# A change to a kernel

A Trainium2 kernel in raw Bass. Each change is traced through the code before it is run; then its result is given, and at the end why.

## The inputs

From the reference program:

~~~python
D_MODEL = 1024
BATCH = 1
SEQ = 512
DEPTH = 1
DEC_BATCH = 1
DEC_SEQ = 32
PAST_LEN = 128
CHUNK = 64
Q_BLOCK = 128
H_A = 8
DH_A = 64
WA = H_A * DH_A
H_B = 8
DK_B = 64
DV_B = 128
QK_B = H_B * DK_B
V_B = H_B * DV_B
CONV_W = 4
CONV_DIM = 2 * QK_B + V_B
N_GROUPS = 4
EXPERTS_PER_GROUP = 8
N_EXPERTS = N_GROUPS * EXPERTS_PER_GROUP
TOP_K = 2
D_EXPERT = 512
MOE_BLOCK = 128
EPS = 1e-6
IN_SPLITS = (WA, WA, WA, H_A, QK_B, QK_B, V_B, H_B, H_B, V_B, D_MODEL, D_MODEL)
D_IN = 3 * WA + H_A + 2 * QK_B + V_B + 2 * H_B + V_B + 2 * D_MODEL
kernel_name = "fox_gdn_hier_moe_streaming_step"
_drawn_inputs = setup_inputs
def setup_inputs(seed: int = 0) -> dict:
    key = jax.random.key(seed)
    ks = jax.random.split(key, 32)
    f32 = jnp.float32
    L = DEPTH
    def nrm(k, shape, scale):
        return jax.random.normal(k, shape, f32) * scale
    def gain(k, shape):
        return 1.0 + 0.05 * jax.random.normal(k, shape, f32)
    dt = jnp.exp(jax.random.uniform(ks[13], (L, H_B), f32, math.log(0.001), math.log(0.1)))
    return {
        "x_prompt": nrm(ks[0], (BATCH, SEQ, D_MODEL), 1.0),
        "x_sample": nrm(ks[1], (DEC_BATCH, DEC_SEQ, D_MODEL), 1.0),
        "cache_fox_k": nrm(ks[2], (L, DEC_BATCH, PAST_LEN, H_A, DH_A), 1.0),
        "cache_fox_v": nrm(ks[3], (L, DEC_BATCH, PAST_LEN, H_A, DH_A), 1.0),
        "cache_fox_logf": jax.nn.log_sigmoid(1.0 + jax.random.normal(ks[4], (L, DEC_BATCH, PAST_LEN, H_A), f32)),
        "state_gdn": nrm(ks[5], (L, DEC_BATCH, H_B, DK_B, DV_B), 0.1),
        "state_gdn_conv": nrm(ks[6], (L, DEC_BATCH, CONV_W - 1, CONV_DIM), 1.0),
        "g_mix": gain(ks[7], (L, D_MODEL)),
        "w_in": nrm(ks[8], (L, D_MODEL, D_IN), D_MODEL ** -0.5),
        "b_f": 1.0 + 0.1 * jax.random.normal(ks[9], (L, H_A), f32),
        "g_qnorm": gain(ks[10], (L, DH_A)),
        "g_knorm": gain(ks[11], (L, DH_A)),
        "w_conv": nrm(ks[12], (L, CONV_W, CONV_DIM), CONV_W ** -0.5),
        "a_log": jnp.log(jax.random.uniform(ks[14], (L, H_B), f32, 1.0, 16.0)),
        "dt_bias": dt + jnp.log(-jnp.expm1(-dt)),
        "g_onorm": gain(ks[15], (L, DV_B)),
        "b_gate": nrm(ks[16], (L, 2 * D_MODEL), 0.1),
        "w_br_a": nrm(ks[17], (L, WA, D_MODEL), WA ** -0.5),
        "w_br_b": nrm(ks[18], (L, V_B, D_MODEL), V_B ** -0.5),
        "w_out": nrm(ks[19], (L, D_MODEL, D_MODEL), D_MODEL ** -0.5),
        "g_ffn": gain(ks[20], (L, D_MODEL)),
        "w_grp": nrm(ks[21], (L, D_MODEL, N_GROUPS), D_MODEL ** -0.5),
        "b_grp": nrm(ks[22], (L, N_GROUPS), 0.01),
        "w_exp": nrm(ks[23], (L, D_MODEL, N_EXPERTS), D_MODEL ** -0.5),
        "b_exp": nrm(ks[24], (L, N_EXPERTS), 0.01),
        "w_e1": nrm(ks[25], (L, N_EXPERTS, D_MODEL, D_EXPERT), D_MODEL ** -0.5),
        "w_e3": nrm(ks[26], (L, N_EXPERTS, D_MODEL, D_EXPERT), D_MODEL ** -0.5),
        "w_e2": nrm(ks[27], (L, N_EXPERTS, D_EXPERT, D_MODEL), D_EXPERT ** -0.5),
    }
def setup_inputs(seed=0):
    import zlib
    import numpy as np
    out = dict(_drawn_inputs(seed))
    spreads = {}
    factors = {'b_grp': 2.777, 'b_exp': 4.275}
    for name, (base, spread) in spreads.items():
        noise = np.random.default_rng([zlib.crc32(name.encode()), seed]).standard_normal(out[name].shape)
        drawn = base * np.exp(spread * noise) if base else spread * noise
        out[name] = __import__('jax').numpy.asarray(drawn.astype(out[name].dtype))
    for name, factor in factors.items():
        out[name] = (out[name] * factor).astype(out[name].dtype)
    return out
~~~

## The kernel

This version passes the check below. Parts that the changes do not touch are left out, as marked.

~~~python
from contextlib import ExitStack
import concourse.bass as bass
from concourse import mybir
DT = mybir.dt
F32, F32R, I32, U32 = DT.float32, DT.float32r, DT.int32, DT.uint32
ALU = mybir.AluOpType
ACT = mybir.ActivationFunctionType
AX = mybir.AxisListType
D = 1024
KD = D // 128
NS, NP = 32, 512
NT = NS + NP
# ... lines 13 to 15 left out
DV = 128
# ... lines 17 to 20 left out
NCC = CONV_CH // 128
NE, GROUPS, PER_GROUP, FE = 32, 4, 8, 512
SLOTS = 64
# ... lines 24 to 31 stand in the diff
NEG = -1e30
PAIR = 32 + H
LOW_HEADS = 4
C_FQ, C_FK, C_FV = 0, WA, 2 * WA
C_LOGF = 3 * WA
C_CONV = C_LOGF + H
# ... lines 38 to 49 left out
        self.sem, self.at, self.made = sem, {n: i + 1 for i, n in enumerate(names)}, 0
# ... lines 51 to 54 left out
    def wait(self, eng, name):
        eng.wait_ge(self.sem, self.at[name])
class Chain:
    def __init__(self, eng, sem, start=0):
        self.eng, self.sem, self.n = eng, sem, start
# ... lines 60 to 63 left out
class Kernel:
    def __init__(self, nc, ins, outs):
        self.nc, self.i, self.o = nc, ins, outs
        self.top = ExitStack()
        self.live, self.at, self.filled = [], {}, {}
    def sb(self, name, shape, dt=F32, ctx=None, high=False):
        size = 4
        for n in shape[1:]:
            size *= n
        size = -(-size // 32) * 32
        low, top = -(-self.nc.sbuf_base // 32) * 32, self.nc.sbuf_top // 32 * 32
        at = top - size if high else low
        for a, b in sorted(self.live, reverse=high):
            if (at >= b) if high else (at + size <= a):
                break
            at = min(at, a - size) if high else max(at, b)
        assert low <= at <= top - size, (name, size, sorted(self.live))
        span = (at, at + size)
        self.live.append(span)
        (ctx or self.top).callback(self.live.remove, span)
        self.at[name] = at
        return self.nc.alloc_sbuf_tensor_at(name, shape, dt, offset=at)
    def over(self, name, shape, dt, of, skip=0):
        return self.nc.alloc_sbuf_tensor_at(name, shape, dt, offset=self.at[of] + skip)
# ... lines 88 to 95 left out
    def sem(self, name, ctx=None):
        s = self.nc.alloc_semaphore(name=name)
        if ctx is None:
            self.stage_sems.append(s)
        return s
# ... lines 101 to 108 left out
    def chain(self, eng, which):
        c = self.chains.get(which)
        if c is None:
            c = self.chains[which] = Chain(eng, self.sem("own_" + which, self.top))
        c.eng = eng
        return c
def build(nc, ins, outs):
    k = Kernel(nc, ins, outs)
    k.chains = {}
# ... lines 118 to 124 stand in the diff
        k.table = nc.dram_tensor("token_rows", [NT, D], F32).ap()
        k.ytok = nc.dram_tensor("choice_rows", [4 * NT, D // 2], F32).ap()
# ... lines 127 to 133 left out
        with ExitStack() as mixer:
# ... lines 135 to 141 left out
            with ExitStack() as k.stream_ctx:
                small = [(0, w_in_cols(k, C_LOGF, H)), (32, w_in_cols(k, C_BETA, H)), (64, w_in_cols(k, C_DECAY, H))]
                columns = [C_CONV + 128 * c for c in range(NCC)] + [C_FQ + 128 * c for c in range(12)] + \
# ... lines 145 to 147 left out
                late = {}
# ... lines 149 to 169 left out
                k.sb("late", [128, 2 * KD * NT + 2 * KD * 512], F32, tail)
# ... lines 171 to 200 left out
    xn = k.sb("nt_xn", [128, 2, D], F32, k.stage)
    g_mix = k.sb("g_mix_rows", [128, D], F32, k.stage)
    junk, rt, rr = k.junk, stat[:, 1], stat[:, 2]
# ... lines 204 to 206 left out
    gain, zeroed = k.sem("nt_gain"), k.sem("nt_zeroed")
    rms = k.sem("nt_rms")
    normed = k.sem("nt_normed")
# ... lines 210 to 349 left out
    ctx = k.mixer
# ... lines 351 to 358 left out
    def __init__(self, k, name, chunks, ctx, emptier=None, sems=None, bank=None, behind=None):
# ... lines 360 to 366 left out
        self.half = k.sem(name + "_half", sems)
        self.bank = bank or (lambda c, h: k.bank[2 * (c % 2) + h])
# ... lines 369 to 374 left out
        before = sum(1 for j in range(c) if self.emptier[j] == self.emptier[c])
# ... lines 376 to 403 left out
    def part(self, pe, c, h, d):
        nk = self.chunks[c][1]
        xhi, xlo = self.k.rows[self.chunks[c][2]]
        if d == 0:
            pe.wait_ge(self.lo, c + 1)
            if self.behind(c) >= 0:
                self.wait_emptied(pe, self.behind(c), h)
        cols = slice(h * HALF, (h + 1) * HALF)
        whi, wlo = self.whi[:, c % OPS, d, :], self.wlo[:, c % RAWS, d, :]
        for n, (w, x) in enumerate(((whi, xhi), (whi, xlo), (wlo, xhi))):
            last = self.k.nc.tensor.matmul(self.bank(c, h)[:, 0:HALF], w, x[:, d, cols],
                                           start=(d == 0 and n == 0), stop=(d == nk - 1 and n == 2))
        if d == nk - 1:
            last.then_inc(self.half, 1)
# ... lines 418 to 427 left out
        self.parts, at = {}, 0
# ... lines 429 to 441 left out
    ctx = k.conv_ctx
# ... lines 443 to 455 left out
        logged, rows, turned, copied = (k.sem("sm_" + n) for n in ("logged", "rows", "turned", "copied"))
# ... lines 457 to 585 left out
        self.squared, self.summed, self.logged, self.rooted, self.scaled = (
            k.sem(f"{name}_{n}") for n in ("squared", "summed", "logged", "rooted", "scaled"))
    def square(self, g, j):
        T, c = self.items[j][0:2]
# ... lines 590 to 636 left out
    R, A, P4 = range(5), range(2), range(4)
# ... lines 638 to 640 left out
    tiles = lambda r: [0] * 4 if r == 0 else [1, 2, 3, 4]
# ... lines 642 to 648 left out
    s_ = k.first_stream
# ... lines 650 to 653 left out
        sb = lambda name, shape, dt=F32: k.sb("g_" + name, shape, dt, ctx)
# ... lines 655 to 660 left out
        S, Sg = sb("states", [128, 2, 4, DV]), sb("state_grown", [128, 4, DV])
# ... lines 662 to 680 left out
        sem = lambda name: k.sem("g_" + name)
# ... lines 682 to 688 left out
        s_out, s_in, s_solved, s_back, s_back_in = (sem("s_" + n) for n in ("out", "in", "solved", "back", "back_in"))
# ... lines 690 to 702 left out
        cleared = mark("cleared", [3, 4])
# ... lines 704 to 707 left out
        V, Ub, O, J = B[0:2], B[2], B[3:5], B[5]
        before, after = lambda t: S[:, (t + 1) % 2], lambda t: S[:, t % 2]
# ... lines 710 to 1134 left out
                def keep(name):
                    for c, h in fill.halves(name):
                        f, i = slice(h * HALF, (h + 1) * HALF), c - c0_ - 8
                        s.wait_ge(s_.half, 2 * c + h + 1)
                        if i >= 2 and h == 0:
                            s.wait_ge(staged[i % 2], 16 * (i // 2))
                        dst = k.fT[:, c - c0_, f] if i < 0 else stage[:, i % 2, f]
                        act(dst, s_.bank(c, h)[:, 0:HALF], ACT.Copy if i < 4 else ACT.Silu).then_inc(s_.emptied_of(c), 1)
                        s_.ahead(s, c, h)
                        if h == 1 and i >= 0:
                            s_.wait_emptied(s, c, 1)
                            s.dma_start(k.vz[i], stage[:, i % 2, :]).then_inc(staged[i % 2], 16)
# ... lines 1147 to 1325 left out
    k.part = k.sb("part", [128, KD, NT], F32, k.mixer, high=True)
# ... lines 1327 to 1334 left out
    nc, ctx = k.nc, k.stage
    s_, fT, vt, kTs = k.first_stream, k.fT, k.vt, k.kTs
    sb = lambda name, shape: k.sb("f1_" + name, shape, F32, ctx)
# ... lines 1338 to 1346 left out
    loaded, tk, tv, kc, vc, past, pastc, rest, restc, v_out, v_in, vp_in, gate, hi = (
        k.sem("f1_" + n) for n in ("loaded", "tk", "tv", "kcopy", "vcopy", "past", "pastc", "rest", "restc", "v_out", "v_in", "vp_in",
                                   "gate", "hi"))
# ... lines 1350 to 1384 left out
            def turn(t, bank, src, turned, copied):
                c0, n = TILES[t]
                if t >= 2:
                    pe.wait_ge(copied, t - 1)
                for c in range(4):
                    last = nc.tensor.transpose(bank[t % 2][0:n, 128 * c:128 * c + 128], src[:, c, c0:c0 + n], k.ident[:])
                last.then_inc(turned, 1)
# ... lines 1392 to 1471 left out
            def keep(name):
                for c, h in fill.halves(name):
                    keep_chunk(c, h)
# ... lines 1475 to 1506 left out
def fox_heads(k):
    nc, ctx = k.nc, k.stage
    s_, fT, vt, vp, kTs = k.first_stream, k.fT, k.vt, k.vp, k.kTs
    A = range(2)
# ... lines 1511 to 1520 left out
    sb = lambda name, shape, dt=F32: k.sb("f_" + name, shape, dt, ctx)
# ... lines 1522 to 1524 left out
    masked, bias, biasc, score, biased, probs, scaled, turned, turnedc, out, outh, outl = (
        k.sem("f_" + n) for n in ("masked", "bias", "biasc", "score", "biased", "probs", "scaled", "turned", "turnedc",
                                  "out", "outh", "outl"))
    low_heads = k.sem("f_low_heads")
    S, T, O, Z = k.bank[2:4], k.bank[4:6], k.bank[6], k.bank[7]
# ... lines 1530 to 1579 left out
            def turn(j):
                p, t = items[j]
                n, nk, blocks = sizes(t)
                pe.wait_ge(scaled, j + 1)
                if j >= 1:
                    pe.wait_ge(turnedc, j)
                for a in A:
                    for i, (m0, mn) in enumerate(blocks):
                        last = nc.tensor.transpose(T[a][0:mn, i * n:i * n + n], pr[0:n, j % 2, a, m0:m0 + mn], k.ident[0:n, 0:n])
                last.then_inc(turned, 1)
# ... lines 1590 to 1669 left out
            def keep(name):
                for c, h in fill.halves(name):
                    if c in GATE_B:
                        b = GATE_B.index(c)
                        if h == 0:
                            s_.wait_emptied(a, BRANCH_B[b - 4], 1)
                        keep_gate(k, a, c, h, k.sgb[:, b % 4, :], 8 + b)
                    s_.ahead(a, c, h)
# ... lines 1678 to 1724 left out
    nc, ctx = k.nc, k.stage
    s_, mp, ms, part = k.first_stream, k.mp, k.ms, k.part
# ... lines 1727 to 1806 left out
        self.turn = {j: n for n, j in enumerate(order + [2 * KD - 2, 2 * KD - 1])}
# ... lines 1808 to 1841 left out
def expert_tensors(k):
    nc, ctx = k.nc, k.experts
# ... lines 1844 to 1850 stand in the diff
        k.w2.append(k.sb(f"e_w2_{s}", [128, FE // 128, D], F32, k.rings))
    s, size = 2, 4 * KD * FE
    k.w1.append(k.over(f"e_w1_{s}", [128, KD, FE], F32, "late", 0))
    k.w3.append(k.over(f"e_w3_{s}", [128, KD, FE], F32, "late", size))
    k.w2.append(k.over(f"e_w2_{s}", [128, FE // 128, D], F32, "late", 2 * size))
# ... lines 1856 to 1862 stand in the diff
    k.nmore = k.sb("more_blocks", [1, 1], I32, ctx)
    k.wt = k.sb("token_weight", [128, 5, 2], F32, ctx)
    keep = lambda name, *dims: k.sb("c_" + name, [128] + list(dims), F32, ctx)
# ... lines 1866 to 1879 stand in the diff
def load_router(k, sp):
    with k.nc.allow_non_contiguous_dma(reason="router columns"):
        for dst, src in ((k.wr[:, :, 0:GROUPS], k.i["w_grp"][0].rearrange("(k p) n -> p k n", p=128)),
                         (k.wr[:, :, 8:], k.i["w_exp"][0].rearrange("(k p) n -> p k n", p=128)),
                         (k.gcol[:], k.i["g_ffn"][0].rearrange("(k p) -> p k", p=128)),
                         (k.br[:, 0:GROUPS], k.i["b_grp"].broadcast_to([128, GROUPS])),
                         (k.br[:, 8:], k.i["b_exp"].broadcast_to([128, NE])),
                         (k.gain[:], k.i["g_ffn"][0].rearrange("(p k) -> p k", k=KD))):
# ... lines 1888 to 1900 left out
def project_and_choose(k):
    nc, o = k.nc, k.out_stream
    V, T = nc.vector, k.early
    xn, xn_s, junk, xT = k.xn, k.xn_s, k.xn_s[:, 0:512], [T(f"xT{m}", 4, 128) for m in range(3)]
    s0, s1, rt, rr = T("sum0", 5), T("sum1", 5), T("root", 5), T("rms", 5)
    iN, sN, token_i = T("iota_i", NE, dt=I32), T("slot_i", 2 * SLOTS, dt=I32), T("token_i", 5, dt=I32)
    gi, gf, pen, em, ei, ef = T("gidx", 8, dt=U32), T("gsel", 1), T("penalty", GROUPS), T("em", NE), T("eidx", 8, dt=U32), T("esel", 2)
# ... lines 1908 to 1917 stand in the diff
    def on_sync(sp):
# ... lines 1919 to 1935 left out
    def on_gpsimd(g):
# ... lines 1937 to 1943 left out
        g.iota(token_i[:, 0:1], pattern=[[0, 1]], base=2 * NP - 2 * NT, channel_multiplier=2).then_inc(made, 1)
        for j in (2 * KD - 2, 2 * KD - 1):
            o.split_lo(g, j)
        for i, t, c0, n in tiles:
            g.wait_ge(k.normed, i + 1)
            if i < 4:
# ... lines 1950 to 1961 stand in the diff
            a.wait_ge(turned, m + 1)
            if m >= 3:
# ... lines 1964 to 1972 stand in the diff
        a.wait_ge(zeroed, 1)
        for i, t, c0, n in tiles:
            a.wait_ge(added0, i + 1)
# ... lines 1976 to 1983 stand in the diff
                move(i, n, 0, TA)
            a.wait_ge(added1, i + 1)
            c(nc.scalar.activation(junk[0:n, :], k.x[0:n, t, 512:], ACT.Square, accum_out=s1[0:n, t:t + 1]))
            nc.scalar.activation(rt[0:n, t:t + 1], s1[0:n, t:t + 1], ACT.Sqrt, bias=s0[0:n, t:t + 1],
                                 scale=1.0 / D).then_inc(rms, 1)
            move(i, n, 1, TB)
            a.wait_ge(inverted, i + 1)
# ... lines 1991 to 1995 left out
    def on_tensor(pe):
        def turn(i, t, n, h, bank):
            if h == 0:
                pe.wait_ge(added0, 5 if i == 0 else i + 1)
            else:
                pe.wait_ge(added1, i + 1)
            if i >= 1:
                pe.wait_ge(moved, 2 * i + h - 1)
            for d in range(4):
                last = nc.tensor.transpose(bank[:, d * n:d * n + n], k.x[0:n, t, 512 * h + 128 * d:512 * h + 128 * d + 128],
                                           k.ident[0:n, 0:n])
            last.then_inc(turned, 1)
# ... lines 2008 to 2017 left out
        def count(i, n):
            pe.wait_ge(chosen, i + 1)
            if i >= 1:
                pe.wait_ge(ranked, i)
                nc.tensor.matmul(C[0:n, 0:NE], k.ones[:, 0:n], run[:, i % 2, :], start=True, stop=False)
            nc.tensor.matmul(C[0:n, 0:NE], k.striu[0:n, 0:n], both[0:n, slot(i), :], start=(i == 0), stop=True).then_inc(counted, 1)
        def place(i, n):
            pe.wait_ge(ranked, i + 1)
            for j in range(2):
                at = 2 * NE * (i == 4) + NE * j
# ... lines 2028 to 2037 stand in the diff
            if i >= 2:
                pe.wait_ge(added1, i - 1)
            o.second_half(pe, P[i % 2], t, i == 0).then_inc(projected, 1)
# ... lines 2041 to 2045 left out
            turn(i, t, n, 1, TB)
# ... lines 2047 to 2060 stand in the diff
        V.memset(k.lg[:], 0.0)
        V.memset(k.gm[:], 0.0)
# ... lines 2063 to 2081 left out
        def ranks(i):
# ... lines 2083 to 2087 left out
            v.wait_ge(counted, i + 1)
            for j in range(2):
                last = V.tensor_tensor_reduce(out=(tmp, em)[j][0:n, :], in0=k.oh[0:n, j, t, :], in1=C[0:n, 0:NE], scale=1.0, scalar=0.0,
                                              op0=ALU.mult, op1=ALU.add, accum_out=k.rank[0:n, j, t:t + 1])
            c(last)
# ... lines 2093 to 2106 stand in the diff
            V.tensor_tensor(k.x[rows, t, 512:], k.x[rows, t, 512:], P[i % 2][rows, :], ALU.add).then_inc(added1, 1)
            if i >= 1:
                ranks(i - 1)
            v.wait_ge(rms, i + 1)
            V.reciprocal(rr[rows, t:t + 1], rt[rows, t:t + 1]).then_inc(inverted, 1)
            v.wait_ge(inverted, i + 1)
# ... lines 2113 to 2130 left out
            v.wait_ge(chosen, i + 1)
# ... lines 2132 to 2134 left out
            else:
                op.then_inc(chosen, 1)
# ... lines 2137 to 2145 stand in the diff
                               op0=ALU.add, op1=ALU.add)
        V.tensor_copy(k.total[:], L[1][:, 0:NE]).then_inc(k.picked, 1)
        v.wait_ge(k.picked, 1)
    return on_sync, on_gpsimd, on_scalar, on_tensor, on_vector
def expert_blocks(k):
    nc = k.nc
    V = nc.vector
# ... lines 2153 to 2170 stand in the diff
    blk, more, tv = T("blk", 10), T("more", 10), T("tokens", 2, 5)
    r1 = k.over("m_rank_oh", [128, 5, 2 * SLOTS], F32, "c_xn")
    last_oh = k.over("m_last_oh", [128, 5, 2 * SLOTS], F32, "c_xn")
    last_rows = k.over("m_last_rows", [128, 5, 128], F32, "e_w1_1")
# ... lines 2175 to 2183 stand in the diff
        "blank", "blanked", "last_made", "last_turned", "last_kept", "last_in", "finished"))
    gathered = k.gathered
# ... lines 2186 to 2200 stand in the diff
                             bounds_check=2 * NT - 1, oob_is_err=False).then_inc(gathered[half], 16)
        g.wait_ge(gathered[half], 16 * n + 16)
    def scatter(g, b, column):
        g.wait_ge(out, b + 1)
        nc.gpsimd.tensor_copy(to[:], k.dst[:, bass.ds(column, 1)]).then_inc(aimed, 1)
        g.wait_ge(aimed, b + 1)
        nc.gpsimd.tensor_tensor(spare[:, 2:3], k.one[0:SLOTS, :], k.one[0:SLOTS, :], ALU.add)
        g.indirect_dma_start(out=k.ytok, out_offset=bass.IndirectOffsetOnAxis(ap=to[:], axis=0),
                             in_=y[:], in_offset=None, bounds_check=4 * NT - 1, oob_is_err=False).then_inc(stored, 16)
    def turn(pe, b, half, n):
        pe.wait_ge(gathered[half], 16 * n + 16)
        wait(pe, copied, 2 * b)
        nc.tensor.matmul(X[0][:, 0:64], xg[lo, half, 0:128], k.ident[lo, lo], start=True, stop=True)
        nc.tensor.transpose(X[1][:, 0:64], xg[hi, half, 0:128], k.ident[hi, hi])
        for d in range(1, 4):
            for a in range(2):
# ... lines 2217 to 2231 stand in the diff
            pe.wait_ge(loaded[u], 16 * nu + 16)
            for d in range(KD):
                if bank == 1 and d == 4:
                    pe.wait_ge(copied, 2 * b + 2)
# ... lines 2236 to 2244 left out
        pe.wait_ge(k.w2_loaded[d2], 16 * nd + 16)
        wait(pe, out, b)
        for f in range(NF):
            for a in range(2):
                last = nc.tensor.matmul(k.bank[4][sl[a], :], hT[:, f % 2, sl[f // 2]],
                                        k.w2[d2][:, f, 512 * a:512 * a + 512], start=(f == 0), stop=(f == NF - 1))
# ... lines 2251 to 2272 stand in the diff
    def loads_up(sp, e, prev, u):
        sp.wait_ge(first, prev + 1)
        load_weights(k, sp, "w_e1", k.w1, k.w1_loaded, e, u)
        sp.wait_ge(up, prev + 1)
        load_weights(k, sp, "w_e3", k.w3, k.w3_loaded, e, u)
    def loads_down(sp, e, prev, d2):
# ... lines 2279 to 2299 stand in the diff
        for m, t in enumerate(ORDER):
            for j in range(2):
                c0, rows = NT * j + ROW0[t], TILES[t][1]
# ... lines 2303 to 2319 stand in the diff
            sp.wait_ge(finished, 2 * m + 2)
            dst = k.o["y_s"][0] if t == 0 else k.o["y_p"][0, 128 * (t - 1):128 * t, :]
            sp.dma_start(dst, k.x[0:rows, t, :]).then_inc(summed, 16)
# ... lines 2323 to 2348 stand in the diff
        nc.gpsimd.tensor_tensor(spare[:, 3:4], k.one[0:SLOTS, :], k.one[0:SLOTS, :], ALU.add).then_inc(all_in, 1)
    def on_tensor(pe):
        def beside(b):
            if b == NE - 2:
                pe.wait_ge(last_made, 1)
                for t, (c0, n) in enumerate(TILES):
# ... lines 2355 to 2369 stand in the diff
        for m, t in enumerate(ORDER):
            rows = TILES[t][1]
            if m == 4:
                pe.wait_ge(finished, 2)
            for a in range(2):
                last = nc.tensor.matmul(END[m][a][0:rows, :], last_rows[sl[a], t, 0:rows], y[sl[a], :],
# ... lines 2376 to 2381 stand in the diff
        def beside(b):
            if b == NE - 2:
                a.wait_ge(last_turned, 1)
                nc.scalar.activation(last_rows[:, 1:5, :], k.bank[6][:].rearrange("p (t n) -> p t n", t=4), ACT.Copy)
                nc.scalar.activation(last_rows[:, 0, 0:NS], k.bank[7][:, 0:NS], ACT.Copy).then_inc(last_kept, 1)
        run_blocks(a, scalar_part, beside)
    def on_vector(v):
# ... lines 2389 to 2394 left out
        def beside(b):
# ... lines 2396 to 2407 left out
            if b == 1:
                c(V.tensor_copy(oi[:, 0], ov[:]))
                cur, step = 0, 1
                while step < NE:
                    c(V.tensor_copy(oi[:, 1 - cur, 0:step], oi[:, cur, 0:step]))
                    c(V.tensor_tensor(oi[:, 1 - cur, step:], oi[:, cur, step:], oi[:, cur, 0:NE - step], ALU.add))
                    cur, step = 1 - cur, 2 * step
# ... lines 2415 to 2429 left out
            def ranked(j):
                return V.tensor_tensor(r1[:], k.slots[:].unsqueeze(1).broadcast_to([128, 5, 2 * SLOTS]),
                                       s_[:, 5 * j:5 * j + 5].unsqueeze(2).broadcast_to([128, 5, 2 * SLOTS]), ALU.is_equal)
            if b == 3:
                c(V.tensor_tensor(b1[:], k.iota[:, 0:MORE].unsqueeze(1).broadcast_to([128, 10, MORE]),
                                  blk[:].unsqueeze(2).broadcast_to([128, 10, MORE]), ALU.is_equal))
                c(V.tensor_tensor(b1[:], b1[:], pairs(tv[:]).unsqueeze(2).broadcast_to([128, 10, MORE]), ALU.mult))
                ranked(0).then_inc(coded, 1)
# ... lines 2438 to 2444 stand in the diff
                c(V.tensor_reduce(ejf[:], cmpj[:], AX.X, ALU.add))
                c(V.tensor_copy(k.eid[:], ejf[0:1, :]))
                V.memset(nothing[:], 0.0).then_inc(blank, 1)
# ... lines 2448 to 2466 left out
        V.tensor_tensor(gd[:], k.lg[:, :, 0:GROUPS], k.gm[:, :, 0:1].broadcast_to([128, 5, GROUPS]), ALU.subtract)
        V.tensor_tensor(e2[:], k.em8[:, :, 1], k.em8[:, :, 0], ALU.subtract).then_inc(diffs, 1)
# ... lines 2469 to 2478 stand in the diff
            for j in range(2):
# ... lines 2480 to 2492 left out
def choices_and_experts(k):
    choices, experts = project_and_choose(k), expert_blocks(k)
    with k.nc.Block() as block:
        @block.sync
        def _(sp):
# ... lines 2498 to 2500 left out
        def _(g):
# ... lines 2502 to 2504 left out
        def _(a):
# ... lines 2506 to 2508 left out
        def _(pe):
# ... lines 2510 to 2512 left out
        def _(v):
# ... lines 2514 to 2537 left out
~~~

## The check

Each version is built for the chip and then run in the instruction-level simulator with its race detector on. The run must end, and the outputs must be finite and agree with the reference within bounds. A version can fail by a data race, a semaphore race, a deadlock, NaN or inf, wrong values, a read of memory that it has not written, or a refusal by the build. The simulator fills memory that was never written with NaN and refuses most reads of bytes that still belong to an earlier tile.

## Change 1, to the kernel above

~~~diff
--- before.py
+++ after.py
@@ -24,8 +24,8 @@
 SPREAD = SLOTS // 16
 MORE = (2 * NT - 1) // SLOTS
 NB = NE + MORE
-UPS, DOWNS = 4, 3
-PAIRS = 2
+RING = 3
+EARLY = 7
 EPS = 1e-6
 RAWS, OPS = 3, 3
 LEAD = OPS - 1
@@ -118,7 +118,7 @@
     with k.top:
         for which in ("vector", "scalar"):
             k.chain(None, which)
-        k.gathered = [k.sem(f"b_gathered{s}", k.top) for s in range(PAIRS)]
+        k.gathered = [k.sem(f"b_gathered{s}", k.top) for s in range(RING)]
         k.got = [k.sem(f"y_got{m}", k.top) for m in range(10)]
         k.late = k.sem("late_stores", k.top)
         k.bank = [k.top.enter_context(nc.psum_tensor(f"bank{b}", [128, 512], F32)) for b in range(8)]
@@ -1844,7 +1844,7 @@
     sem = lambda name: k.sem(name, ctx)
     k.w1, k.w3, k.w2 = [], [], []
     k.w1_loaded, k.w3_loaded, k.w2_loaded = ([sem(f"{w}_loaded{s}") for s in range(n)]
-                                             for w, n in (("w1", UPS), ("w3", UPS), ("w2", DOWNS)))
+                                             for w, n in (("w1", RING + 1), ("w3", RING + 1), ("w2", RING)))
     for s in range(2):
         k.w1.append(k.sb(f"e_w1_{s}", [128, KD, FE], F32, k.rings))
         k.w3.append(k.sb(f"e_w3_{s}", [128, KD, FE], F32, k.rings))
@@ -1856,7 +1856,7 @@
     k.w1.append(k.over("e_w1_3", [128, KD, FE], F32, "late", 3 * size))
     k.w3.append(k.sb("e_w3_3", [128, KD, FE], F32, k.rings, high=True))
     k.halves = k.table.rearrange("t (two n) -> (t two) n", two=2)
-    k.router_loaded = sem("router_loaded")
+    k.router_loaded, k.turned, k.copied = (sem(n) for n in ("router_loaded", "b_turned", "b_copied"))
     k.idx = k.sb("slot_token", [128, NB], I32, ctx)
     k.dst = k.sb("slot_target", [128, NB], I32, ctx)
     k.eid = k.sb("more_expert", [1, MORE], I32, ctx)
@@ -1866,14 +1866,14 @@
     k.lg, k.gm, k.em8, k.rank = keep("logits", 5, NL), keep("gmax", 5, 8), keep("emax", 5, 8), keep("rank", 2, 5)
     k.oh, k.iota, k.token, k.total = keep("oh", 2, 5, NE), keep("iota", NE), keep("token", 5), keep("total", NE)
     k.slots, k.half = keep("slots", 2 * SLOTS), keep("half", 2)
-    k.first_oh = k.sb("c_first_oh", [NS, SLOTS], F32, ctx)
-    k.first_idx, k.last_tabled = k.sb("c_first_idx", [128, 1], I32, ctx), sem("last_tabled")
+    k.last_tabled, k.cleared = sem("last_tabled"), sem("b_cleared")
     k.gain = k.sb("g_ffn_runs", [128, KD], F32, ctx)
-    k.xn, k.xg = keep("xn", D), k.sb("b_rows", [128, PAIRS, D // 2], F32, ctx)
+    k.xn, k.xg = keep("xn", D), k.sb("b_rows", [128, RING, D // 2], F32, ctx)
+    k.first_oh = k.over("c_first_oh", [128, 5, SLOTS], F32, "b_rows")
     k.sb("b_work", [128, D], F32, ctx)
     k.xT = k.over("b_xT", [128, KD, SLOTS], F32, "b_work")
-    k.act = k.over("b_silu", [128, FE // 2], F32, "b_work", 4 * KD * SLOTS)
-    k.hm = k.over("b_hidden", [128, FE // 2], F32, "b_work", 4 * KD * SLOTS + 2 * FE)
+    k.hm = k.over("b_hidden", [128, FE // 2], F32, "b_work", 4 * KD * SLOTS)
+    k.hT = k.over("b_hiddenT", [128, 2, 128], F32, "b_work", 4 * KD * SLOTS + 2 * FE)
     k.xn_s = k.over("c_xn_sample", [128, D], F32, "b_work")
     k.early = lambda name, *dims, dt=F32: k.within("c_" + name, [128] + list(dims), dt, "e_w3_3", size)
     k.wr, k.br, k.gcol = k.early("w_router", KD, NL), k.early("b_router", NL), k.early("g_ffn_cols", KD)
@@ -1908,10 +1908,12 @@
     both, run, tmp = T("both", 3, NE), T("run", 2, NE), T("tmp", NE)
     r1, b1 = [T(f"rank_oh{j}", 2 * SLOTS) for j in range(2)], T("blk_oh", 2, NE)
     made, padded, zeroed, based, weighed, added0, added1, squared, rms, tabled, turned, moved, scored, biased, chosen, \
-        counted, ranked, listed, projected, cleared, tabulated, inverted, k.picked, k.normed = (k.sem("c_" + n) for n in (
+        counted, ranked, listed, projected, columns, inverted, k.picked, k.normed = (k.sem("c_" + n) for n in (
             "made", "padded", "zeroed", "based", "weighed", "added0", "added1", "squared", "rms", "tabled", "turned", "moved",
-            "scored", "biased", "chosen", "counted", "ranked", "listed", "projected", "cleared", "tabulated", "inverted", "picked", "normed"))
+            "scored", "biased", "chosen", "counted", "ranked", "listed", "projected", "columns", "inverted", "picked", "normed"))
     sums = both[:, 0:2, :].rearrange("p a e -> p (a e)")
+    other, scaled = T("first_other", SLOTS), T("first_scaled", 1)
+    k.columns = columns
     P, TA, TB, L, C, S = k.bank[0:2], k.bank[2], k.bank[3], k.bank[4:6], k.bank[6], k.bank[7]
     slot = lambda i: i % 2 if i < 4 else 2
     tiles = [(i, t, TILES[t][0], TILES[t][1]) for i, t in enumerate(ORDER)]
@@ -1950,12 +1952,7 @@
                 g.dma_start(k.table[ROW0[t]:ROW0[t] + n, :], xn[0:n, :]).then_inc(tabled, 16)
             else:
                 g.dma_start(k.table[ROW0[t]:ROW0[t] + n, :], xn_s[0:n, :]).then_inc(k.last_tabled, 16)
-        g.wait_ge(cleared, 1)
         g.wait_ge(tabled, 64)
-        g.wait_ge(tabulated, 1)
-        g.indirect_dma_start(out=k.xg[:, 0, :], out_offset=None, in_=k.halves[0:2 * NP, :],
-                             in_offset=bass.IndirectOffsetOnAxis(ap=k.first_idx[:], axis=0),
-                             bounds_check=2 * NP - 1, oob_is_err=False).then_inc(k.gathered[0], 16)
     def on_scalar(a):
         def move(i, n, h, bank):
             m = 2 * i + h
@@ -1964,9 +1961,6 @@
                 a.wait_ge(scored, m - 2)
             nc.scalar.activation(xT[m % 3][:, :, 0:n], bank[:, 0:4 * n].rearrange("p (k n) -> p k n", k=4), ACT.Copy)\
                 .then_inc(moved, 1)
-        def clear(s):
-            nc.scalar.activation(k.xg[:, s, :], k.striu[:, 0:1].broadcast_to([128, D // 2]), ACT.Copy)\
-                .then_inc(cleared, 1)
         c = k.chain(a, "scalar")
         for j in (2 * KD - 2, 2 * KD - 1):
             o.split_hi(a, j)
@@ -1976,8 +1970,8 @@
             nc.scalar.activation(junk[0:n, :], k.x[0:n, t, 0:512], ACT.Square, accum_out=s0[0:n, t:t + 1]).then_inc(squared, 1)
             a.wait_ge(squared, i + 1)
         move(0, tiles[0][3], 0, TA)
-        for s in range(PAIRS):
-            clear(s)
+        for s in range(1, RING):
+            nc.scalar.activation(k.xg[:, s, :], k.striu[:, 0:1].broadcast_to([128, D // 2]), ACT.Copy).then_inc(k.cleared, 1)
         a.wait_ge(based, 1)
         for i, t, c0, n in tiles:
             if i >= 1:
@@ -2028,10 +2022,14 @@
                 last = nc.tensor.matmul(S[:, at:at + NE], r1[j][0:n, :], b1[0:n, j, :],
                                         start=(i in (0, 4) and j == 0), stop=(i >= 3 and j == 1))
             last.then_inc(listed, 1)
-        def keep_busy(n):
-            pe.wait_ge(k.w1_loaded[0], 16)
-            for _ in range(n):
-                nc.tensor.matmul(P[1][:, 0:256], k.ones[:], k.w1[0][:, 0, 0:256], start=True, stop=True)
+        def first_rows(i):
+            t, n = tiles[i][1], tiles[i][3]
+            pe.wait_ge(columns, i + 1)
+            for d in range(KD):
+                last = nc.tensor.matmul(TA[:, SLOTS * d:SLOTS * d + SLOTS], k.x[0:n, t, :].rearrange("n (p k) -> n k p", k=KD)[:, d, :],
+                                        k.first_oh[0:n, t, :], start=(i == 0 and d == 0), stop=(i == 4 and d == KD - 1))
+            if i == 4:
+                last.then_inc(k.turned, 1)
         for i, t, c0, n in tiles:
             if i >= 1:
                 turn(i, t, n, 0, TA)
@@ -2047,14 +2045,15 @@
             if 1 <= i < 4:
                 place(i - 1, tiles[i - 1][3])
             score(i, n, 1)
-            if i == 4:
-                place(3, tiles[3][3])
-                keep_busy(3)
+        place(3, tiles[3][3])
+        first_rows(0)
+        first_rows(1)
         count(4, tiles[4][3])
         pe.wait_ge(chosen, 6)
         nc.tensor.matmul(L[1][:, 0:NE], k.ones[:], run[:, 1, :], start=True, stop=True).then_inc(counted, 1)
+        for i in range(2, 5):
+            first_rows(i)
         place(4, tiles[4][3])
-        keep_busy(5)
     def on_vector(v):
         c = k.chain(v, "vector")
         V.memset(s0[:], 0.0).then_inc(zeroed, 1)
@@ -2093,14 +2092,11 @@
             for j in range(2):
                 last = V.tensor_scalar(r1[j][0:n, :], k.slots[0:n, :], k.rank[0:n, j, t:t + 1], None, ALU.is_equal)
             last.then_inc(ranked, 1)
-            if i == 4:
-                v.wait_ge(ranked, 5)
-                c(V.tensor_scalar(em[0:n, :], r1[1][0:n, 0:NE], k.oh[0:n, 1, t, 0:1], None, ALU.mult))
-                c(V.scalar_tensor_tensor(out=k.first_oh[:, 0:NE], in0=r1[0][0:n, 0:NE], scalar=k.oh[0:n, 0, t, 0:1],
-                                         in1=em[0:n, :], op0=ALU.mult, op1=ALU.add))
-                c(V.tensor_scalar(em[0:n, :], r1[1][0:n, NE:SLOTS], k.oh[0:n, 1, t, 0:1], None, ALU.mult))
-                c(V.scalar_tensor_tensor(out=k.first_oh[:, NE:SLOTS], in0=r1[0][0:n, NE:SLOTS], scalar=k.oh[0:n, 0, t, 0:1],
-                                         in1=em[0:n, :], op0=ALU.mult, op1=ALU.add))
+            v.wait_ge(ranked, i + 1)
+            V.tensor_scalar(scaled[0:n, :], k.oh[0:n, 0, t, 0:1], rr[0:n, t:t + 1], None, ALU.mult)
+            c(V.tensor_scalar(other[0:n, :], r1[1][0:n, 0:SLOTS], k.oh[0:n, 1, t, 0:1], rr[0:n, t:t + 1], ALU.mult, ALU.mult))
+            V.scalar_tensor_tensor(out=k.first_oh[0:n, t, :], in0=r1[0][0:n, 0:SLOTS], scalar=scaled[0:n, :], in1=other[0:n, :],
+                                   op0=ALU.mult, op1=ALU.add).then_inc(columns, 1)
         for i, t, c0, n in tiles:
             rows = slice(0, n)
             v.wait_ge(projected, i + 1)
@@ -2137,9 +2133,13 @@
             if i == 4:
                 v.wait_ge(listed, 4)
                 c(V.tensor_copy(sums, S[:, 0:2 * NE]))
-                V.scalar_tensor_tensor(out=k.first_idx[:], in0=sums[:, 0:1], scalar=k.half[:, 0:1],
-                                       in1=sums[:, NE:NE + 1], op0=ALU.add, op1=ALU.add).then_inc(tabulated, 1)
         ranks(4)
+        v.wait_ge(k.turned, 1)
+        v.wait_ge(k.last_tabled, 16)
+        for a in range(2):
+            f = slice(4 * a, 4 * a + 4)
+            V.tensor_tensor(k.xT[:, f], TA[:, 4 * SLOTS * a:4 * SLOTS * a + 4 * SLOTS].rearrange("p (k s) -> p k s", k=4),
+                            k.gain[:, f].unsqueeze(2).broadcast_to([128, 4, SLOTS]), ALU.mult).then_inc(k.copied, 1)
         v.wait_ge(listed, 5)
         c(V.tensor_tensor(sums, sums, S[:, 2 * NE:4 * NE], ALU.add))
         V.scalar_tensor_tensor(out=k.idx[:, 0:NE], in0=sums[:, 0:NE], scalar=k.half[:, 0:1], in1=sums[:, NE:2 * NE],
@@ -2153,18 +2153,18 @@
     FH, NF = FE // 2, FE // 128
     further = -(-NT // SLOTS)
     ctx = k.stage
-    at = k.sb("b_index", [128, PAIRS], I32, ctx)
+    at = k.sb("b_index", [128, RING], I32, ctx)
     to = k.sb("b_target", [128, 1], I32, ctx)
     spare = k.sb("b_spare", [SLOTS, 4], F32, ctx)
     xg = k.xg
-    xT, act, hm = k.xT, k.act, k.hm
-    hT = k.sb("b_hiddenT", [128, 2, 128], F32, ctx)
+    xT, hm, hT = k.xT, k.hm, k.hT
     y = k.over("b_y", [128, D // 2], F32, "late", 16 * KD * FE)
     T = lambda name, *dims: k.sb("m_" + name, [128] + list(dims), F32, ctx)
     which, second, target = T("sums", 2 * NE), T("second", NE), T("target", NE)
     gd, e2, gs, wa = T("gdiff", 5, GROUPS), T("e2", 5), T("gsum", 5), T("wa", 5)
     full, ov, oi, ob = T("full", further - 1), T("over", NE), T("cum", 2, NE), T("before", NE)
-    obr, cmpq, q, s_ = T("obr", 10), T("cmpq", 10, further - 1), T("q", 10), T("s", 10)
+    obr, q, s_ = T("obr", 10), T("q", 10), T("s", 10)
+    cmpq = k.over("m_cmpq", [128, 10, further - 1], F32, "c_xn")
     past = 4 * 5 * 2 * SLOTS
     cmpt = k.over("m_cmpt", [128, NE, further - 1], F32, "c_xn", past)
     tmp = k.over("m_tmp", [128, 10, NE], F32, "c_xn", past)
@@ -2175,9 +2175,11 @@
     nothing = k.over("b_nothing", [128, D // 2], F32, "c_xn", 2 * D)
     ohw = T("last_weight", 2, 5)
     other = k.over("m_other", [128, 2 * SLOTS], F32, "c_xn", past)
-    b1, cmpj, ejf = T("blk_oh", 10, MORE), k.over("m_cmpj", [128, MORE, NE], F32, "c_xn"), T("ejf", MORE)
-    names = ("index", "turned", "copied", "first", "up", "silu", "hidden", "hturned", "hcopied", "down", "out")
-    index, turned, copied, first, up, silu, hidden, hturned, hcopied, down, out = (k.sem("b_" + n) for n in names)
+    b1 = k.over("m_blk_oh", [128, 10, MORE], F32, "c_xn", past)
+    cmpj, ejf = k.over("m_cmpj", [128, MORE, NE], F32, "c_xn"), T("ejf", MORE)
+    names = ("index", "first", "up", "silu", "hidden", "hturned", "hcopied", "down", "out")
+    turned, copied = k.turned, k.copied
+    index, first, up, silu, hidden, hturned, hcopied, down, out = (k.sem("b_" + n) for n in names)
     aimed, targets, diffs, exps, coded, listed, planned, all_in, added, summed = (k.sem("m_" + n) for n in (
         "aimed", "targets", "diffs", "exps", "coded", "listed", "planned", "all_in", "added", "summed"))
     blank, blanked, last_made, last_turned, last_kept, last_in, finished = (k.sem("m_" + n) for n in (
@@ -2186,15 +2188,14 @@
     stored = k.sem("b_stored")
     lo, hi = slice(0, 64), slice(64, 128)
     sl = (lo, hi)
-    S, M, R, X = k.bank[7], k.bank[6], k.bank[5], (k.bank[0], k.bank[5])
-    placed, joined = (k.sem("b_" + n) for n in ("placed", "joined"))
+    S, M, X = k.bank[7], k.bank[6], (k.bank[0], k.bank[5])
     def wait(eng, sem, value):
         if not isinstance(value, int) or value > 0:
             eng.wait_ge(sem, value)
     def fetch(g, b, half, n, prev):
         wait(g, turned, prev + 1)
         nc.gpsimd.tensor_copy(at[:, half:half + 1], k.idx[:, bass.ds(b, 1)]).then_inc(index, 1)
-        g.wait_ge(index, b + 1 - PAIRS)
+        g.wait_ge(index, b + 1 - RING)
         nc.gpsimd.tensor_tensor(spare[:, 0:1], k.one[0:SLOTS, :], k.one[0:SLOTS, :], ALU.add)
         g.indirect_dma_start(out=xg[:, half, :], out_offset=None, in_=k.halves,
                              in_offset=bass.IndirectOffsetOnAxis(ap=at[:, half:half + 1], axis=0),
@@ -2217,15 +2218,9 @@
                 last = nc.tensor.transpose(X[a][:, 64 * d:64 * d + 64], xg[sl[a], half, 128 * d:128 * d + 128],
                                            k.ident[sl[a], sl[a]])
         return last
-    def place_first(pe):
-        pe.wait_ge(k.picked, 1)
-        pe.wait_ge(k.normed, 5)
-        for h in range(2):
-            last = nc.tensor.matmul(R[sl[h], :], k.first_oh[:], k.xn_s[0:NS, 512 * h:512 * h + 512], start=True, stop=True)
-        last.then_inc(placed, 1)
-        pe.wait_ge(joined, 1)
     def products(pe, b, u, nu, d2, nd, half, m):
-        turn(pe, b, half, m).then_inc(turned, 1)
+        if half is not None:
+            turn(pe, b, half, m).then_inc(turned, 1)
         pe.wait_ge(copied, 2 * b + 1)
         wait(pe, hidden, b)
         for bank, w, loaded, made in ((1, k.w1, k.w1_loaded, first), (2, k.w3, k.w3_loaded, up)):
@@ -2251,22 +2246,22 @@
         last.then_inc(down, 1)
     def scalar_part(a, b, u, nu, d2, nd, half, m):
         a.wait_ge(first, b + 1)
-        wait(a, hidden, b)
-        nc.scalar.activation(act[:], k.bank[1][:, 0:FH], ACT.Silu).then_inc(silu, 1)
+        wait(a, hturned, b)
+        nc.scalar.activation(hm[:], k.bank[1][:, 0:FH], ACT.Silu).then_inc(silu, 1)
         a.wait_ge(down, b + 1)
         wait(a, stored, 16 * b)
         nc.scalar.activation(y[:], k.bank[4][:], ACT.Copy).then_inc(out, 1)
     def vector_part(v, b, u, nu, d2, nd, half, m):
-        v.wait_ge(turned, b + 1)
-        wait(v, up, b)
-        for a in range(2):
-            f = slice(4 * a, 4 * a + 4)
-            nc.vector.tensor_tensor(xT[:, f], X[a][:, 0:4 * SLOTS].rearrange("p (k s) -> p k s", k=4),
-                                    k.gain[:, f].unsqueeze(2).broadcast_to([128, 4, SLOTS]), ALU.mult).then_inc(copied, 1)
+        if half is not None:
+            v.wait_ge(turned, b + 1)
+            wait(v, up, b)
+            for a in range(2):
+                f = slice(4 * a, 4 * a + 4)
+                nc.vector.tensor_tensor(xT[:, f], X[a][:, 0:4 * SLOTS].rearrange("p (k s) -> p k s", k=4),
+                                        k.gain[:, f].unsqueeze(2).broadcast_to([128, 4, SLOTS]), ALU.mult).then_inc(copied, 1)
         v.wait_ge(silu, b + 1)
         v.wait_ge(up, b + 1)
-        wait(v, hturned, b)
-        nc.vector.tensor_tensor(hm[:], act[:], k.bank[2][:, 0:FH], ALU.mult).then_inc(hidden, 1)
+        nc.vector.tensor_tensor(hm[:], hm[:], k.bank[2][:, 0:FH], ALU.mult).then_inc(hidden, 1)
         v.wait_ge(hturned, b + 1)
         wait(v, down, b)
         nc.vector.tensor_copy(hT[:].rearrange("p c s -> p (c s)"), k.bank[3][:, 0:256]).then_inc(hcopied, 1)
@@ -2279,21 +2274,29 @@
         sp.wait_ge(down, prev + 1)
         load_down(k, sp, e, d2)
     LAST = NE - 2
+    def places(b):
+        up_at = (b, 0) if b <= RING else ((b - 1) % RING, (b - 1) // RING)
+        return up_at + (b % RING, b // RING) + ((None, None) if b == 0 else (b % RING, b // RING - (b % RING == 0)))
     def run_blocks(eng, part, beside=lambda s: None):
-        for b in range(NE - 1):
-            part(eng, b, b % UPS, b // UPS, b % DOWNS, b // DOWNS, b % PAIRS, b // PAIRS)
+        for b in range(EARLY):
+            part(eng, b, *places(b))
             beside(b)
         eng.wait_ge(planned, 1)
         n = eng.value_load(k.nmore[0:1, 0:1], min_val=0, max_val=MORE)
+        with eng.Fori(EARLY // RING, LAST // RING - 1) as i:
+            for s in range(RING):
+                d2, past_d2 = (s + 1) % RING, (s + 1) // RING
+                part(eng, RING * i + s + 1, s, i, d2, i + past_d2, d2, i + past_d2 - (d2 == 0))
+        for b in range(LAST - RING + 1, NE - 1):
+            part(eng, b, *places(b))
+            beside(b)
+        u, nu, d2, nd, half, m = places(LAST)
         with eng.If(n > 0):
             with eng.Fori(0, n) as j:
-                part(eng, j + NE - 1, LAST % UPS, j + LAST // UPS + 1, LAST % DOWNS, j + LAST // DOWNS + 1,
-                     LAST % PAIRS, j + LAST // PAIRS + 1)
-        part(eng, n + NE - 1, (NE - 1) % UPS, (NE - 1) // UPS, (NE - 1) % DOWNS, (NE - 1) // DOWNS,
-             (NE - 1) % PAIRS, (NE - 1) // PAIRS)
+                part(eng, j + NE - 1, u, j + nu + 1, d2, j + nd + 1, half, j + m + 1)
+        part(eng, n + NE - 1, *places(NE - 1))
         return n
-    yrows = k.over("y_rows", [128, 5, 2, D], F32, "e_w1_0")
-    assert k.at["e_w2_0"] == k.at["e_w1_0"] + 8 * KD * FE
+    yrows = k.over("y_rows", [128, 5, 2, D], F32, "late", 6 * KD * FE)
     whole = k.ytok.rearrange("(m two) n -> m (two n)", two=2)
     def load_rows(eng):
         eng.wait_ge(all_in, 1)
@@ -2303,17 +2306,25 @@
                 eng.dma_start(yrows[0:rows, t, j, :], whole[c0:c0 + rows, :]).then_inc(k.got[2 * m + j], 16)
     END = [k.bank[5:7], [k.bank[7], k.bank[0]], k.bank[1:3], k.bank[3:5], k.bank[5:7]]
     def on_sync(sp):
-        for b in range(UPS, NE):
-            loads_up(sp, b, b - UPS, b % UPS)
-            loads_down(sp, b - 1, b - 1 - DOWNS, (b - 1) % DOWNS)
-        loads_down(sp, NE - 1, NE - 1 - DOWNS, (NE - 1) % DOWNS)
+        for b in range(RING + 1, EARLY):
+            loads_up(sp, b, b - RING - 1, (b - 1) % RING)
+            loads_down(sp, b - 1, b - 1 - RING, (b - 1) % RING)
+        loads_down(sp, EARLY - 1, EARLY - 1 - RING, (EARLY - 1) % RING)
+        with sp.Fori(EARLY // RING, LAST // RING) as i:
+            for s in range(RING):
+                b = RING * i + s + 1
+                loads_up(sp, b, b - RING, s)
+                loads_down(sp, b, b - RING, (s + 1) % RING)
+        loads_up(sp, NE - 1, NE - 1 - RING, (NE - 2) % RING)
+        loads_down(sp, NE - 1, NE - 1 - RING, (NE - 1) % RING)
         sp.wait_ge(planned, 1)
         n = sp.value_load(k.nmore[0:1, 0:1], min_val=0, max_val=MORE)
+        u, nu, d2, nd, half, m = places(LAST)
         with sp.If(n > 0):
             with sp.Fori(0, n) as j:
                 e = sp.value_load(k.eid[0:1, bass.ds(j, 1)], min_val=0, max_val=NE - 1)
-                loads_up(sp, e, j + LAST, LAST % UPS)
-                loads_down(sp, e, j + LAST, LAST % DOWNS)
+                loads_up(sp, e, j + LAST, u)
+                loads_down(sp, e, j + LAST, d2)
         load_rows(sp)
         for m, t in enumerate(ORDER):
             c0, rows = TILES[t]
@@ -2323,26 +2334,37 @@
         sp.wait_ge(summed, 80)
         sp.wait_ge(k.late, 16 * 4)
     def on_gpsimd(g):
+        g.wait_ge(k.last_tabled, 16)
         g.wait_ge(k.picked, 1)
-        g.wait_ge(k.last_tabled, 16)
-        g.indirect_dma_start(out=xg[:, 1, :], out_offset=None, in_=k.halves,
-                             in_offset=bass.IndirectOffsetOnAxis(ap=k.idx[:, 1:2], axis=0),
-                             bounds_check=2 * NT - 1, oob_is_err=False).then_inc(gathered[1], 16)
+        g.wait_ge(k.cleared, RING - 1)
+        for b in range(1, RING):
+            g.indirect_dma_start(out=xg[:, b, :], out_offset=None, in_=k.halves,
+                                 in_offset=bass.IndirectOffsetOnAxis(ap=k.idx[:, b:b + 1], axis=0),
+                                 bounds_check=2 * NT - 1, oob_is_err=False).then_inc(gathered[b], 16)
         g.wait_ge(targets, 1)
-        for b in range(NE - 1):
-            if b + PAIRS < NE:
-                fetch(g, b + PAIRS, b % PAIRS, b // PAIRS + 1, b)
+        g.wait_ge(k.cleared, RING)
+        def step(b, half, m, more=True):
+            if more:
+                fetch(g, b + RING, half, m, b)
             scatter(g, b, b)
-            if b == 8:
-                g.wait_ge(blank, 1)
-                g.indirect_dma_start(out=k.ytok, out_offset=bass.IndirectOffsetOnAxis(ap=k.dst[:, NE - 1:NE], axis=0),
-                                     in_=nothing[:], in_offset=None, bounds_check=4 * NT - 1, oob_is_err=False)\
-                    .then_inc(blanked, 16)
+        for b in range(EARLY):
+            step(b, *places(b + RING)[4:])
+        g.wait_ge(blank, 1)
+        g.indirect_dma_start(out=k.ytok, out_offset=bass.IndirectOffsetOnAxis(ap=k.dst[:, NE - 1:NE], axis=0),
+                             in_=nothing[:], in_offset=None, bounds_check=4 * NT - 1, oob_is_err=False)\
+            .then_inc(blanked, 16)
         g.wait_ge(planned, 1)
         n = g.value_load(k.nmore[0:1, 0:1], min_val=0, max_val=MORE)
+        with g.Fori(EARLY // RING, LAST // RING - 1) as i:
+            for s in range(RING):
+                half = (s + 1) % RING
+                step(RING * i + s + 1, half, i + 1 + (s + 1) // RING - (half == 0))
+        for b in range(LAST - RING + 1, NE - 1):
+            step(b, b % RING, (b + RING) // RING, b + RING < NE)
+        u, nu, d2, nd, half, m = places(LAST)
         with g.If(n > 0):
             with g.Fori(0, n) as j:
-                fetch(g, j + NE, 0, j + NE // PAIRS, j + NE - 2)
+                fetch(g, j + NE, half, j + m + 1, j + LAST)
                 scatter(g, j + NE - 1, j + NE)
         g.wait_ge(stored, n * 16 + 16 * (NE - 1))
         g.wait_ge(blanked, 16)
@@ -2355,15 +2377,14 @@
                     place = k.bank[6][:, 128 * (t - 1):128 * t] if t else k.bank[7][:, 0:NS]
                     last = nc.tensor.transpose(place, last_oh[0:n, t, :], k.ident[0:n, 0:n])
                 last.then_inc(last_turned, 1)
-            if b not in (4, 6):
+            if b not in (4, 5):
                 return
-            j = b // 2 - 2
+            j = b - 4
             pe.wait_ge(coded, j + 1)
             for t in range(5):
                 last = nc.tensor.matmul(M[:, MORE * j:MORE * j + MORE], r1[:, t, :], b1[:, 5 * j + t, :],
-                                        start=(b == 4 and t == 0), stop=(b == 6 and t == 4))
+                                        start=(b == 4 and t == 0), stop=(b == 5 and t == 4))
             last.then_inc(listed, 1)
-        place_first(pe)
         n = run_blocks(pe, products, beside)
         pe.wait_ge(last_kept, 1)
         pe.wait_ge(out, n + NE)
@@ -2376,6 +2397,8 @@
                                         start=True, stop=True)
             last.then_inc(last_in, 1)
     def on_scalar(a):
+        a.wait_ge(turned, 1)
+        nc.scalar.activation(xg[:, 0, :], k.striu[:, 0:1].broadcast_to([128, D // 2]), ACT.Copy).then_inc(k.cleared, 1)
         a.wait_ge(diffs, 1)
         nc.scalar.activation(gd[:], gd[:], ACT.Exp).then_inc(exps, 1)
         nc.scalar.activation(e2[:], e2[:], ACT.Exp).then_inc(exps, 1)
@@ -2438,7 +2461,7 @@
             if b == 5:
                 v.wait_ge(listed, 1)
                 ranked(1).then_inc(coded, 1)
-            if b == 7:
+            if b == 6:
                 v.wait_ge(listed, 2)
                 c(V.tensor_tensor(cmpj[:], oi[:, 1].unsqueeze(1).broadcast_to([128, MORE, NE]),
                                   k.iota[:, 0:MORE].unsqueeze(2).broadcast_to([128, MORE, NE]), ALU.is_le))
@@ -2469,10 +2492,6 @@
         c(V.tensor_copy(which[:], S[:, 0:2 * NE]))
         c(V.tensor_tensor(which[:], which[:], S[:, 2 * NE:4 * NE], ALU.add))
         aim(which, NE, k.dst[:, 0:NE]).then_inc(targets, 1)
-        v.wait_ge(placed, 1)
-        v.wait_ge(k.gathered[0], 16)
-        V.tensor_tensor(xg[:, 0, :], xg[:, 0, :], R[:], ALU.add).then_inc(joined, 1)
-        v.wait_ge(k.last_tabled, 16)
         run_blocks(v, vector_part, beside)
         for m, t in enumerate(ORDER):
             rows = TILES[t][1]
~~~

### Trace

**Step 1. The diff in order.**
- Constants: `RING = 3`, `EARLY = 7` replace `UPS, DOWNS = 4, 3` and `PAIRS = 2`. `gathered` becomes three semaphores.
- Tensors: `b_rows` has three slots. `first_oh` overlays slot 0, `hT` moves into `b_work`, `act` goes, and `turned`, `copied`, `cleared` are shared.
- Choice stage: `columns`, `other`, `scaled` are new. The gather through `first_idx` and `keep_busy` go. `first_rows` accumulates in TA (bank 2), and vector writes `xT` from TA.
- Expert stage: `cmpq` and `b1` overlay `c_xn`. `place_first` and `joined` go, `hm` is updated in place, and block 0 has `half` None.
- Loops: blocks 0..6 static, `Fori`, 28..30 static, extras, last. `yrows` moves into `late`.
- `beside` numbers: 6 to 5 (tensor), 7 to 6 (vector). The blanking scatter follows block 6.

**Step 2. Bytes of the overlays.** `b_work` is 4096 B. `xT` takes 0..2048, `hm` 2048..3072 and `hT` 3072..4096, an exact fit. `first_oh` is 5*64*4 = 1280 B inside slot 0 of 2048 B. `late` is (8704+8192)*4 = 67584 B. Its weights end at 65536, where `y` takes 2048. `yrows` starts at 24576 and holds 40960, ending at 65536. Resident tensors grow by 2048 less 256 and 32, while the stage loses `hT`, `b1` and `cmpq`. The total cannot be formed.

**Step 3. Is the first block's arithmetic right?** The stationary operand is `x` viewed "n (p k) -> n k p" at d, [n,128]. The moving one is `first_oh` [n,64]. Output [128,64] lands at columns 64*d, eight of which fill 512 fp32, one bank. Element p*8+d matches `gain` "(p k) -> p k". The one start flag clears the bank's bits; the other seven column groups then overwrite on first touch and accumulate for i=1..4, which is the idiom of the PSUM page of the Trainium skill. The rms factor enters through `scaled` and `other`, and unfilled slots get zero. Tile 4 uses 32 rows, all written. Both pointer scalars of `other` are fp32.

**Step 4. Can the reordered tensor queue deadlock?** `place(3)` needs `ranked` 4, from `ranks(3)` in vector iteration 4. `first_rows(0)` and `(1)` need `columns` 1 and 2, already made. Vector then waits `listed` 4, which `place(3)` gives, and `ranks(4)` waits `counted` 5, which `count(4)` gives. `first_rows(4)` needs `columns` 5 from `ranks(4)` and raises `turned` to 1. `place(4)` needs `ranked` 5. Every producer precedes its waiter, so no cycle appears.

**Step 5. `xT` against `xn_s`.** Vector waits `turned` 1 and `last_tabled` 16 before writing `xT`. The sample row store has therefore landed, and the removed `place_first` was the other reader. `junk` is written before `rms`, which vector has waited on. Scalar writes `hm` after `first`, which follows `copied`.

**Step 6. Banks.** Block 0 writes bank 1, waits `copied` 2 at d=4, and only then reaches bank 2, so TA has been read. `turn(1)` writes bank 5, which held L[1]. `copied` 2 comes before the read into `k.total`, so it does not guard that read. However `turn(1)` waits `gathered[1]`, and that gather is issued after `g.wait_ge(k.picked, 1)`. The guard survives by that route.

**Step 7. Row slots.** Scalar clears slots 1 and 2 early. Slot 0 is cleared after `turned` 1, and gpsimd waits `cleared` 3 before its first fetch. Slot 0 serves blocks 3, 6, ..., 30 with m 0..9, the extras with j+10. Slot 1 serves 1, 4, ..., 31, and block 31 has m = 10. `places(31)` gives (1, 10). `index`: block 3 waits 1, block 31 waits 29, extra 0 waits 30, each matching its own increment.

**Step 8. Weights.** Up slots: block 4 (0,1), block 7 (0,2), block 30 (2,9), block 31 (0,10). Sync loads 4 behind 0, 7 behind 4, 31 behind 28, whose slot is 27%3 = 0. Down slot of 31 is 1, behind 28. Extras use up 2 and down 0, as block 30 did, with nu 10+j and nd 11+j. The compute `Fori` 2..8 covers blocks 7..27; sync's 2..9 covers 7..30. With i=2, s=2: block 9, up (2,2), down (0,3), rows (0,2), equal to `places(9)`.

**Step 9. `hm` in place.** Scalar's block b write waits `hturned` b, so the earlier transposes have read it. Vector waits `silu` b+1. The product has one PSUM input. Bank 1 is rewritten after `hidden` b.

**Step 10. `beside` is skipped for 7..27.** Tensor: `coded` 1 from b=3, `listed` 1 at b=4, `coded` 2 at b=5, `listed` 2 at tensor b=5, used by vector b=6. Each tensor part precedes the vector beside that it needs. `planned` must now rise by block 6, and `last_made` must be raised in 0..6 or 28..30. Both increments are in left-out lines, so this stays open.

**Step 11. Final rows.** `yrows` overlays w3_2, w2_2 and w1_3. `all_in` follows the scatter of every block but the last, which uses up slot 0 and down slot 1, disjoint. `last_rows` on w1_1 comes after block 29, its last user.

**Step 12. What did the removed `v.wait_ge(k.gathered[0], 16)` also order?** It placed vector after gpsimd's `tabled` 64, hence after the stores reading `k.xn`. Now vector part 1 regains that through `turned` 2 and `gathered[1]`. For `beside(0)` there is only `last_tabled`, a store from `xn_s`. If `cmpt` on `c_xn` is written at b=0, the order rests on that store's completion, or on another wait, such as the writer of `xn_s` waiting `tabled` 64. The lines for both are left out. `cmpq` has the same dependence if used at b=0; `r1` and `b1` come at b=3 and are safe.

**Step 13. `b1` over `c_xn` + 2560.** It spans 640 B and shares bytes with `tmp`, `cmpt`, `other`, `nothing`. `nothing` is written after `listed` 2, when tensor has read `b1`. In b=3 the build of `b1` is followed by `ranked(0)`, which ends at 2560. `cmpj` follows `listed` 2 also.

**Step 14. Weighing.** All printed counts agree. The remaining doubts are the possible race on `c_xn` in block 0, then the unseen `planned` and `last_made` places, then space. The riskiest new access is the overlay of `first_oh` on row slot 0, closed by `a.wait_ge(turned, 1)` with `g.wait_ge(k.cleared, RING)`. A pass is forecast.

Verdict before the run: it passes the check (chance of passing: 69 in 100).

### Result

The version passed the check. It also gave the right result on a Trainium2 chip.

## Why change 1 passed

A near version failed with a data race:

~~~text
RaceCondition: Single-core race (core 0)
WRITE(y_rows_8485) without proper synchronization with prior op READ(e_w1_0_8390) which is PE instruction #6095, but this WRITE is only synchronized with PE instructions through #6073. The current op is SDMA packets on HWDGE queue of SP (qSPDynamicHW) engines 0,1,2,3,4,5,6,7,8,9,10,11,12,13,14,15 (#251 on engine 0).
Prior Instruction I-10534 :  PE Matmult wait:S[b_copied]>=R[PE_tmp_10531] out=[dt.float32@bank1_set:[[512, 64], [1, 256]]] in=[dt.float32@e_w1_0_8390_set+2048:[[4096, 128], [1, 256]], dt.float32@b_xT_8421_set+256:[[512, 128], [1, 64]]] start_tensor_calc=False stop_tensor_calc=False tile_size=(128, 64) tile_position=(0, 0) 
[cut]
~~~

From that version to this one:

~~~diff
--- before.py
+++ after.py
@@ -2297,6 +2297,5 @@
         part(eng, n + NE - 1, *places(NE - 1))
         return n
-    yrows = k.over("y_rows", [128, 5, 2, D], F32, "e_w1_0")
-    assert k.at["e_w2_0"] == k.at["e_w1_0"] + 8 * KD * FE
+    yrows = k.over("y_rows", [128, 5, 2, D], F32, "late", 6 * KD * FE)
     whole = k.ytok.rearrange("(m two) n -> m (two n)", two=2)
     def load_rows(eng):
~~~

The easiest place to break was `yrows`. `load_rows` waits only for `all_in`, which follows `g.wait_ge(stored, n * 16 + 16 * (NE - 1))`: every block except the last has been scattered. The last block may still be reading its weights. Its slots come from `places(NE - 1)`: up slot 30 % 3 = 0, down slot 31 % 3 = 1.

In the near version `yrows` lay over `e_w1_0`, and the run reports the SP queue's write of `y_rows` against a PE read of `e_w1_0` at +2048. That matmul waits for `b_copied` against a register, so it is likely the block after the extras, whose index is `n + NE - 1`. In the kernel before the change the last block used up slot 31 % 4 = 3 and down slot 1, so slot 0 was free.

This version puts `yrows` at `"late", 6 * KD * FE`, bytes 24576 to 65536. That covers the second half of `w3` slot 2, all of `w2` slot 2, and `w1` slot 3. Up slot 2 was last used by block 30 or an extra, `w2` slot 2 by block 29, `w1` slot 3 by block 3. All of these precede `all_in`. `y` begins at 65536, just past the rows. The rule comes from the code's waits and offsets; the message confirms it.

The trace in hindsight. The forecast was right. Step 11 decided it: it saw that `all_in` leaves out the last block and that up slot 0 and down slot 1 are "disjoint" from the `late` range. Step 14 named the overlay of `first_oh` as the riskiest access, while the near version's race was at `yrows`. Steps 10 and 12 rested on left-out lines. The pass settles for the simulator that `planned` and `last_made` are raised in time and that no race on `c_xn` in block 0 was reported, and that the space of step 2 suffices. The right result on the chip agrees but does not prove every order.

To carry over. When a change alters how many slots a weight ring has, recompute which slot the last block uses, and check every buffer laid over the ring that is written under a wait which leaves that block out.
